# A change to a kernel

A Trainium2 kernel in raw Bass. Each change is traced through the code before it is run; then its result is given, and at the end why.

## The inputs

From the reference program:

~~~python
D_MODEL = 1024
BATCH = 1
SEQ = 256
DEPTH = 2
CHUNK = 64
Q_BLOCK = 128
MLA_HEADS = 8
MLA_Q_LORA = 384
MLA_KV_LORA = 256
MLA_NOPE_DIM = 64
MLA_ROPE_DIM = 32
MLA_V_DIM = 64
ROPE_THETA = 10000.0
SWA_Q_HEADS = 8
SWA_KV_HEADS = 2
SWA_HEAD_DIM = 64
SWA_WINDOW = 128
SWA_WINDOW_CHUNKS = SWA_WINDOW // CHUNK
DENSE_FF = 2816
N_EXPERTS = 8
TOP_K = 2
EXPERT_FF = 3584
N_DENSE = (DEPTH + 1) // 2
N_MOE = DEPTH // 2
N_BRANCHES = 2
RMS_EPS = 1e-6
NEG_INF = -1e30
IN_SIZES = (
    MLA_Q_LORA,
    MLA_KV_LORA,
    MLA_ROPE_DIM,
    SWA_Q_HEADS * SWA_HEAD_DIM,
    SWA_KV_HEADS * SWA_HEAD_DIM,
    SWA_KV_HEADS * SWA_HEAD_DIM,
    N_BRANCHES * D_MODEL,
)
IN_COLS = sum(IN_SIZES)
IN_OFFSETS = [int(v) for v in np.cumsum(IN_SIZES)[:-1]]
kernel_name = "hybrid_mla_swa_sink_moe_streaming"
_drawn_inputs = setup_inputs
def setup_inputs(seed: int = 0) -> dict:
    key = jax.random.key(seed)
    ks = jax.random.split(key, 32)
    f32 = jnp.float32
    def nrm(k, shape, fan_in):
        return jax.random.normal(k, shape, f32) * (fan_in ** -0.5)
    def gain(k, shape):
        return 1.0 + 0.1 * jax.random.normal(k, shape, f32)
    return {
        "x": jax.random.normal(ks[0], (BATCH, SEQ, D_MODEL), f32),
        "g_attn_norm": gain(ks[1], (DEPTH, D_MODEL)),
        "w_in": nrm(ks[2], (DEPTH, D_MODEL, IN_COLS), D_MODEL),
        "b_gate": 0.1 * jax.random.normal(ks[3], (DEPTH, N_BRANCHES * D_MODEL), f32),
        "g_q_norm": gain(ks[4], (DEPTH, MLA_Q_LORA)),
        "w_q_up": nrm(ks[5], (DEPTH, MLA_Q_LORA, MLA_HEADS * (MLA_NOPE_DIM + MLA_ROPE_DIM)), MLA_Q_LORA),
        "g_kv_norm": gain(ks[6], (DEPTH, MLA_KV_LORA)),
        "w_kv_up": nrm(ks[7], (DEPTH, MLA_KV_LORA, MLA_HEADS * (MLA_NOPE_DIM + MLA_V_DIM)), MLA_KV_LORA),
        "sinks": jax.random.normal(ks[8], (DEPTH, SWA_Q_HEADS), f32),
        "w_br_mla": nrm(ks[9], (DEPTH, MLA_HEADS * MLA_V_DIM, D_MODEL), MLA_HEADS * MLA_V_DIM),
        "w_br_swa": nrm(ks[10], (DEPTH, SWA_Q_HEADS * SWA_HEAD_DIM, D_MODEL), SWA_Q_HEADS * SWA_HEAD_DIM),
        "w_out": nrm(ks[11], (DEPTH, D_MODEL, D_MODEL), D_MODEL),
        "g_ffn_norm": gain(ks[12], (DEPTH, D_MODEL)),
        "dense_w_gate": nrm(ks[13], (N_DENSE, D_MODEL, DENSE_FF), D_MODEL),
        "dense_w_up": nrm(ks[14], (N_DENSE, D_MODEL, DENSE_FF), D_MODEL),
        "dense_w_down": nrm(ks[15], (N_DENSE, DENSE_FF, D_MODEL), DENSE_FF),
        "w_router": nrm(ks[16], (N_MOE, D_MODEL, N_EXPERTS), D_MODEL),
        "moe_w_gate": nrm(ks[17], (N_MOE, N_EXPERTS, D_MODEL, EXPERT_FF), D_MODEL),
        "moe_w_up": nrm(ks[18], (N_MOE, N_EXPERTS, D_MODEL, EXPERT_FF), D_MODEL),
        "moe_w_down": nrm(ks[19], (N_MOE, N_EXPERTS, EXPERT_FF, D_MODEL), EXPERT_FF),
        "g_final": gain(ks[20], (D_MODEL,)),
    }
def setup_inputs(seed=0):
    import zlib
    import numpy as np
    out = dict(_drawn_inputs(seed))
    spreads = {}
    factors = {'g_q_norm': 3.485, 'sinks': 2.873}
    for name, (base, spread) in spreads.items():
        noise = np.random.default_rng([zlib.crc32(name.encode()), seed]).standard_normal(out[name].shape)
        drawn = base * np.exp(spread * noise) if base else spread * noise
        out[name] = __import__('jax').numpy.asarray(drawn.astype(out[name].dtype))
    for name, factor in factors.items():
        out[name] = (out[name] * factor).astype(out[name].dtype)
    return out
~~~

## The kernel

This version passes the check below. Parts that the changes do not touch are left out, as marked.

~~~python
from contextlib import ExitStack
import concourse.bass as bass
from concourse import mybir
F32 = mybir.dt.float32
F32R = mybir.dt.float32r
I32 = mybir.dt.int32
ALU = mybir.AluOpType
ACT = mybir.ActivationFunctionType
AX = mybir.AxisListType.X
P = 128
D = 1024
SEQ = 256
NB = SEQ // P
KD = D // P
DEPTH = 2
# ... lines 16 to 21 left out
KQ, KKV = Q_LORA // P, KV_LORA // P
SW_KV, SW_D = 2, 64
FF = 2816
NE = 8
# ... lines 26 to 28 left out
SWA_SCALE = float(SW_D) ** -0.5
# ... lines 30 to 40 left out
S, SE = 3, 4
N = 512
# ... lines 43 to 53 left out
K_IDENT = K_DIST + SEQ
K_BEFORE = K_IDENT + P
K_IOTA = K_BEFORE + P
K_LOWER = K_IOTA + SEQ
K_ROW = K_LOWER + NE * NE
K_KEEP = K_ROW + NB * NE
K_SPARE = K_KEEP + NB * NE
K_ALL = K_SPARE + 2 * NB
SPARE = NE * P
G_LAYER = KD + KQ + KKV + KD
G_ATTN, G_Q, G_KV, G_FFN = 0, KD, KD + KQ, KD + KQ + KKV
# ... lines 65 to 76 left out
def trunk(nc, x, w_in, b_gate, w_q_up, w_kv_up, sinks, w_br_mla, w_br_swa, w_out, dense_w_gate, dense_w_up,
# ... lines 78 to 85 left out
        for c0, n in PROJ:
# ... lines 87 to 121 left out
    UM = len(units)
    assert UM == at[1, "ffn"]
    with ExitStack() as ctx:
        used = [(nc.sbuf_base + 31) // 32 * 32]
        def place(name, shape, dt, offset=None):
            size = 4
            for s in shape[1:]:
                size *= s
            if offset is None:
                offset = used[0]
                used[0] += (size + 31) // 32 * 32
            assert offset + size <= nc.sbuf_usable_end, (name, offset + size)
            return nc.alloc_sbuf_tensor_at(name, shape, dt, offset=offset)
        def sem(name):
            return ctx.enter_context(nc.semaphore(name))
# ... lines 137 to 139 left out
        xs = place("xs", [P, NB, D], F32)
        o_xn = used[0]
        xn = place("xn", [P, NB, D], F32)
# ... lines 143 to 146 left out
        hTh = place("hTh", [P, KD, SEQ], F32R)
        hTl = place("hTl", [P, KD, SEQ], F32R)
# ... lines 149 to 155 left out
        sg = place("sg", [P, 2, N], F32, o_o)
        av = place("av", [P, 2, N], F32, o_o + 4096)
# ... lines 158 to 162 left out
        o_g = used[0]
# ... lines 164 to 167 left out
        heTl = place("heTl", [P, KD, P], F32R, o_g + 4096)
        oe = place("oe", [P, D], F32, o_g + 8192)
        pick = place("pick", [P, NB, P], F32, o_g + 12288)
        cw = place("cw", [P, NB, P], F32, o_g + 13312)
# ... lines 172 to 177 stand in the diff
        o_kT = used[0]
        kT = place("kT", [P, HEADS, SEQ], F32)
        gfin = place("gfin", [P, D], F32, o_kT)
# ... lines 181 to 189 left out
        cst = place("cst", [P, K_ALL], F32)
        gcol = place("gcol", [P, DEPTH * G_LAYER], F32)
        sk = place("sk", [P, DEPTH, HEADS], F32)
        sk_neg = place("sk_neg", [P, DEPTH, HEADS], F32)
        ones = place("ones", [P, P], F32)
        krt = place("krt", [P, 4, NB * HALF], F32)
        st = place("st", [P, 16], F32)
        eps = place("eps", [P, 1], F32)
        nm = place("nm", [P, 2, 4], F32)
        sink_d = place("sink_d", [P, NB, HEADS], F32)
        sink_e = place("sink_e", [P, NB, HEADS], F32)
        sums = place("sums", [P, 2, NB, HEADS], F32)
# ... lines 202 to 210 stand in the diff
        rank = place("rank", [P, NB, NE], F32, o_sx + 1088)
        mask = place("mask", [P, NB, NE], F32, o_sx + 1152)
        lmax = place("lmax", [P, NB], F32, o_sx + 1216)
        pe8 = place("pe8", [P, NB, NE], F32, o_sx + 1248)
        psum8 = place("psum8", [P, NB], F32, o_sx + 1312)
        comb = place("comb", [P, NB, NE], F32, o_sx + 1344)
        pos = place("pos", [P, NB, NE], F32, o_sx + 1408)
        most = place("most", [P, 1], F32, o_sx + 1472)
# ... lines 219 to 228 left out
        A = [ctx.enter_context(nc.psum_tensor(f"A{i}", [P, N], F32)) for i in range(4)]
        T = [ctx.enter_context(nc.psum_tensor(f"T{i}", [P, N], F32)) for i in range(2)]
        DN = [ctx.enter_context(nc.psum_tensor(f"DN{i}", [P, N], F32)) for i in range(2)]
        TB = T + DN
        ident = cst[:, K_IDENT:K_IDENT + P]
        before = cst[:, K_BEFORE:K_BEFORE + P]
        raw_landed = [sem(f"raw_landed{i}") for i in range(R)]
        hi_done = sem("hi_done")
        lo_done = sem("lo_done")
        unit_used = sem("unit_used")
# ... lines 239 to 244 left out
        sink_landed = sem("sink_landed")
        rows_landed = sem("rows_landed")
        sink_negated = sem("sink_negated")
        router_landed = sem("router_landed")
        gfin_landed = sem("gfin_landed")
        bg_landed = [sem(f"bg_landed{i}") for i in range(2)]
        out_landed = sem("out_landed")
        ones_set = sem("ones_set")
        act_own = sem("act_own")
        dve_own = sem("dve_own")
# ... lines 255 to 261 stand in the diff
            return KD * (NORM_AT[n] - 1) + k
        proj_act, proj_dve = layered("proj_act"), layered("proj_dve")
# ... lines 264 to 276 left out
        mg_T, mg_hi, mg_lo = layered("mg_T"), layered("mg_hi"), layered("mg_lo")
        x_added = layered("x_added")
# ... lines 279 to 289 stand in the diff
        zero_set, zero_landed = sem("zero_set"), sem("zero_landed")
        weighed, scattered, he_landed = sem("weighed"), sem("scattered"), sem("he_landed")
        rows_landed_out, weights_known, back_landed = sem("rows_out"), sem("weights_known"), sem("back_landed")
        pool_own = sem("pool_own")
        oe_full, oe_act, oe_dve = sem("oe_full"), sem("oe_act"), sem("oe_dve")
        last_full, last_added, last_squared = sem("last_full"), sem("last_added"), sem("last_squared")
# ... lines 296 to 309 left out
        def split_hi(act, u, e=None):
            n = UNIT if u >= UM else units[u][1] * units[u][2]
            act.wait_ge(raw_landed[u % R], 16 * (u // R + 1) + times(e, 16 * EU // R))
            g = u - UM + times(e, EU) if in_main(u) else None
# ... lines 314 to 320 stand in the diff
        def split_lo(dve, u, e=None):
            n = UNIT if u >= UM else units[u][1] * units[u][2]
            dve.wait_ge(hi_done, u + 1 + times(e, EU))
            hi, lo = split_slot(u, e)
            nc.vector.tensor_tensor(lo[:, :n], raw[:, u % R, :n], hi[:, :n].bitcast(F32), ALU.subtract
                                    ).then_inc(lo_done, 1)
        class Lead:
            def __init__(self, eng, split, first, last, e=None):
                self.eng, self.split, self.next, self.last, self.e = eng, split, first, last, e
            def to(self, u):
                while self.next < min(u, self.last):
                    self.split(self.eng, self.next, self.e)
                    self.next += 1
        def split_tile(u, kk, n, c0=0, width=None, e=None):
            a = kk * n + c0
            b = a + (n if width is None else width)
            hi, lo = split_slot(u, e)
            return hi[:, a:b], lo[:, a:b]
        def product(o, hi, lo, wh, wl, start, stop):
            nc.tensor.matmul(o, hi, wh, start=start, stop=False)
            nc.tensor.matmul(o, hi, wl, start=False, stop=False)
            return nc.tensor.matmul(o, lo, wh, start=False, stop=stop)
# ... lines 343 to 348 left out
        BR = [[A[:2], A[2:]], [DN, T]]
        MB = A[:2] + T
# ... lines 351 to 356 stand in the diff
            if j < DG:
                return [(b, h, [DN, T][b][h]) for b in range(NB) for h in range(2)]
# ... lines 359 to 421 left out
        def _(act):
            own = [0]
            def done(ins):
                own[0] += 1
                ins.then_inc(act_own, 1)
                return own[0]
# ... lines 428 to 431 left out
            def root(n):
                for b in range(NB):
                    v = done(nc.scalar.activation(xn[:, b, :], xs[:, b, :], ACT.Square, accum_out=st[:, b:b + 1]))
                act.wait_ge(act_own, v)
                nc.scalar.activation(st[:, 2:4], st[:, 0:2], ACT.Sqrt, scale=1.0 / D, bias=eps[:]
                                     ).then_inc(norm_root, 1)
            def norm_high(n, gains, fills=range(4)):
                for i in fills:
                    act.wait_ge(norm_T, 4 * (NORM_AT[n] - 2) + i + 1)
                    for kk in range(2):
                        k = 2 * i + kk
                        nc.scalar.activation(hTh[:, k, :], TB[i][:, kk * SEQ:(kk + 1) * SEQ], ACT.Copy,
                                             scale=gcol[:, gains + k:gains + k + 1]).then_inc(norm_hi, 1)
# ... lines 445 to 457 left out
            for l in range(DEPTH):
# ... lines 459 to 560 left out
                for f in range(NF):
# ... lines 562 to 570 left out
                    if f == 4:
                        act.wait_ge(gate_added[l], 4)
# ... lines 573 to 581 stand in the diff
                    act.wait_ge(gate_added[l], 6 + 2 * n)
# ... lines 583 to 586 left out
                for i in range(4):
                    lead.to(at[l, "out"] + (1 if i < 2 else 3))
                    act.wait_ge(mg_T[l], i + 1)
# ... lines 590 to 598 stand in the diff
                    u0 = at[0, "ffn"]
                    for j in range(DG + 1):
# ... lines 601 to 603 left out
                        if j < DG:
                            act.wait_ge(unit_used, u + 2)
# ... lines 606 to 610 left out
                        if j:
                            m = min(N, FF - (j - 1) * N)
                            for b in range(NB):
                                q = NB * (j - 1) + b
                                act.wait_ge(ff_T[0], q + 1)
# ... lines 616 to 629 stand in the diff
                for kk in range(4):
                    k = 4 * i + kk
                    c = G_LAYER + G_FFN + k
                    nc.scalar.activation(heTh[:, k, :], T[i][:, kk * P:(kk + 1) * P], ACT.Copy,
                                         scale=gcol[:, c:c + 1]).then_inc(he_hi, 1)
            def expert(base, n, e, following):
# ... lines 636 to 665 left out
                act.wait_ge(unit_used, base + EU + e * EU)
                nc.scalar.activation(oe[:, 0:N], DN[0][:], ACT.Copy).then_inc(oe_act, 1)
# ... lines 668 to 670 left out
            def last_root():
                nc.scalar.activation(st[:, 14:15], eps[:], ACT.Sqrt)
                for b in range(NB):
                    low, high, below = (st[:, 3 * b + i:3 * b + i + 1] for i in range(3))
# ... lines 675 to 690 stand in the diff
            more = act.value_load(flag[0:1, 0:1], min_val=0, max_val=1)
            with act.If(more < 1):
                last_root()
            with act.Else():
                act.wait_ge(unit_used, UM + NE * EU)
# ... lines 696 to 699 left out
                act.wait_ge(x_added[1], X_AGAIN + 4 * NE)
                last_root()
        @block.vector
        def _(dve):
            own = [0]
            def done(ins):
                own[0] += 1
                ins.then_inc(dve_own, 1)
                return own[0]
            def settle():
                dve.wait_ge(dve_own, own[0])
# ... lines 711 to 722 left out
            def invert(n):
                dve.wait_ge(norm_root, NORM_AT[n])
                nc.vector.reciprocal(st[:, 12:14], st[:, 2:4]).then_inc(norm_inv, 1)
                dve.wait_ge(norm_inv, NORM_AT[n])
            def norm_low(n, gains, fills=range(4)):
                for i in fills:
                    dve.wait_ge(norm_hi, split_of(n, 2 * i + 2))
                    for kk in range(2):
                        k = 2 * i + kk
                        nc.vector.scalar_tensor_tensor(
                            hTl[:, k, :], TB[i][:, kk * SEQ:(kk + 1) * SEQ], gcol[:, gains + k:gains + k + 1],
                            hTh[:, k, :].bitcast(F32), ALU.mult, ALU.subtract).then_inc(norm_lo, 1)
            nc.vector.memset(ones[:], 1.0).then_inc(ones_set, 1)
            nc.vector.memset(eps[:], EPS).then_inc(ones_set, 1)
            for l in range(DEPTH):
# ... lines 738 to 884 left out
                def merged_low(half):
                    for i in range(2 * half, 2 * half + 2):
                        lead.to(at[l, "out"] + (1 if i < 2 else 3))
                        dve.wait_ge(mg_hi[l], i + 1)
                        nc.vector.tensor_tensor(hTl[:, 2 * i:2 * i + 2, :],
                                                MB[i][:].rearrange("p (k t) -> p k t", k=2),
                                                hTh[:, 2 * i:2 * i + 2, :].bitcast(F32), ALU.subtract
                                                ).then_inc(mg_lo[l], 1)
                for kind in range(2):
                    for n in range(2):
# ... lines 895 to 903 stand in the diff
                        dve.wait_ge(gate_ready[l], 4 * n + 4)
# ... lines 905 to 909 left out
                        if kind:
                            dve.wait_ge(gated[l], 4 + 2 * (n + 1))
                            for b in range(NB):
# ... lines 913 to 928 stand in the diff
                        u = u0 + group_at(j)
                        lead.to(u + (4 if j < DG else 1))
# ... lines 931 to 950 left out
                        for g in {0: [], DG - 1: [], DG: [DG - 1, DG]}.get(j, [j]):
                            if g == DG:
                                lead.to(at[1, "in"] + 1)
                            for i, (b, h, bank) in enumerate(down_order(g)):
                                if i == 3:
                                    dve.wait_ge(unit_used, u0 + down_at(g - 1, DG) + (2 if g < DG else m // SEQ))
                                else:
                                    dve.wait_ge(down_done, 3 * (g - 1) + i + 1)
                                c = xs[:, b, h * N:(h + 1) * N]
# ... lines 960 to 1010 stand in the diff
                dve.wait_ge(selected, chosen_before + 1)
                for b in range(NB):
                    nc.vector.tensor_scalar(pick[:, b], cst[:, K_IOTA + turn * P:K_IOTA + (turn + 1) * P],
                                            posc[:, b:b + 1], None, ALU.is_equal).then_inc(picked, 1)
            def weigh(turn, col, chosen_before, placed=False):
                if not placed:
                    nc.vector.tensor_copy(posc[:], pos[:, :, bass.ds(col, 1)].rearrange("p b a -> p (b a)")
                                          ).then_inc(selected, 1)
                nc.vector.tensor_copy(combc[:], comb[:, :, bass.ds(col, 1)].rearrange("p b a -> p (b a)")
                                      ).then_inc(selected, 1)
                dve.wait_ge(selected, chosen_before + (1 if placed else 2))
                for b in range(NB):
                    nc.vector.tensor_scalar(cw[:, b], cst[:, K_IOTA + turn * P:K_IOTA + (turn + 1) * P],
                                            posc[:, b:b + 1], combc[:, b:b + 1], ALU.is_equal, ALU.mult
                                            ).then_inc(weighed, 1)
# ... lines 1026 to 1039 left out
            def add_spread(b, banks, full, value, added):
                for h in range(2):
                    dve.wait_ge(full, value + h)
                    c = xs[:, b, h * N:(h + 1) * N]
                    nc.vector.tensor_tensor(c, banks[h][:], c, ALU.add).then_inc(added, 1)
            def expert(base, n, e, following):
                ahead = Lead(dve, split_lo, base, base + EU + (S if following else 0), e)
                ahead.next += S
                for j in range(EG + 1):
                    u = base + group_at(j)
                    ahead.to(u + (5 if j < EG else 2))
                    if j:
# ... lines 1052 to 1059 stand in the diff
                        dve.wait_ge(silu_done[1], EG * n + j + 1 + e * EG)
                        nc.vector.tensor_tensor(av[:, j % 2], A[2 + j % 2][:], sg[:, j % 2], ALU.mult
# ... lines 1062 to 1067 left out
                ahead.to(base + EU + S)
                if n == 0 and e:
# ... lines 1070 to 1079 stand in the diff
                dve.wait_ge(x_added[1], X_AGAIN)
                for b in range(NB):
                    add_spread(b, A[2 * b:], last_full, 2 * b + 1, last_added)
            def last_rows():
                dve.wait_ge(gfin_landed, 16)
                for b in range(NB):
                    dve.wait_ge(norm_root, NORM_AT[4] + b)
                    nc.vector.reciprocal(st[:, 12 + b:13 + b], st[:, 8 + b:9 + b]).then_inc(norm_inv, 1)
                    dve.wait_ge(norm_inv, NORM_AT[4] + b)
                    nc.vector.scalar_tensor_tensor(gout[:, b, :], xs[:, b, :], st[:, 12 + b:13 + b], gfin[:],
                                                   ALU.mult, ALU.mult).then_inc(rows_ready, 1)
            more = dve.value_load(flag[0:1, 0:1], min_val=0, max_val=1)
            with dve.If(more < 1):
                last_adds()
                last_rows()
# ... lines 1095 to 1102 stand in the diff
                    expert(UM + NE * EU, NE, e, False)
                    for b in range(NB):
                        add_spread(b, DN, oe_full, 2 * b + 1 + e * 4, x_added[1])
                dve.wait_ge(x_added[1], X_AGAIN + 4 * NE)
                last_rows()
        @block.tensor
        def _(pe):
            def turn_x(n, x_there, halves):
                for i in range(4):
                    if i % 2 == 0:
                        pe.wait_ge(x_there, halves[i // 2])
                    for kk in range(2):
                        for b in range(NB):
                            k = 2 * i + kk
                            last = nc.tensor.transpose(TB[i][:, (kk * NB + b) * P:(kk * NB + b + 1) * P],
                                                       xs[:, b, k * P:(k + 1) * P], ident)
                    last.then_inc(norm_T, 1)
# ... lines 1120 to 1132 left out
            def stir(count):
                for i in range(count):
                    nc.tensor.matmul(A[3][:, 0:P], ones[:], ones[:], start=True, stop=True)
# ... lines 1136 to 1150 left out
            for l in range(DEPTH):
# ... lines 1152 to 1308 left out
                def projected(n, half):
                    pe.wait_ge(mg_lo[l], 2 * half + 2)
                    columns(at[l, "out"] + 2 * half + n, 4 * half, 4, KD, N, hTh, hTl, OUT[n])
# ... lines 1312 to 1321 left out
                projected(0, 0)
# ... lines 1323 to 1332 stand in the diff
                        n = min(N, FF - j * N)
                        u = u0 + group_at(j)
                        if j < DG:
                            if j:
                                pe.wait_ge(silu_done[0], NB * j)
                            for h in range(2):
                                pe.wait_ge(norm_lo, split_of(2, 4 * (h + 1)))
# ... lines 1340 to 1357 left out
                        if j:
# ... lines 1359 to 1361 left out
                            for r in range(kt // 2):
                                pe.wait_ge(lo_done, ud + r + 1)
                                for i, (b, h, bank) in enumerate(down_order(j)):
                                    for kk in range(2):
                                        k = 2 * r + kk
                                        wh, wl = split_tile(ud + r, kk, D, h * N, N)
                                        last = product(bank[:], aTh[:, b, k, :], aTl[:, b, k, :], wh, wl,
                                                       k == 0, k == kt - 1)
                                    if i == 3:
# ... lines 1371 to 1398 stand in the diff
                    k = 4 * i + kk
                    for b in range(NB):
                        last = nc.tensor.matmul(T[i][:, kk * P:(kk + 1) * P], xn[:, b, k * P:(k + 1) * P],
# ... lines 1402 to 1413 left out
            def expert(base, n, e, following):
                def products(u, h, bank):
                    pe.wait_ge(lo_done, u + 1 + e * EU)
                    for kk in range(4):
                        k = 4 * h + kk
# ... lines 1419 to 1431 stand in the diff
                        pe.wait_ge(ff_ready[1], EG * n + j + e * EG)
# ... lines 1433 to 1436 left out
                        if following and j == EG:
                            pe.wait_ge(he_lo, 8 * n + 12 + e * 8)
# ... lines 1439 to 1456 left out
                    if j:
# ... lines 1458 to 1462 left out
                        for i in range(2):
                            pe.wait_ge(lo_done, ud + i + 1 + e * EU)
                            for kk in range(2):
                                k = 2 * i + kk
                                for h in range(2):
                                    wh, wl = split_tile(ud + i, kk, D, h * N, N, e)
                                    last = product(DN[h][:], aTh[:, q, k, :], aTl[:, q, k, :], wh, wl,
                                                   j == 1 and k == 0, j == EG and k == 3)
                            last.then_inc(unit_used, 1)
# ... lines 1472 to 1479 stand in the diff
            pe.wait_ge(oe_dve, NE)
# ... lines 1481 to 1494 left out
        def _(pool):
# ... lines 1496 to 1508 left out
            def done(ins):
                own[0] += 1
                ins.then_inc(pool_own, 1)
            def settle():
                pool.wait_ge(pool_own, own[0])
# ... lines 1514 to 1529 left out
            for r in range(2):
# ... lines 1531 to 1537 left out
                done(pool.tensor_tensor(row_sum[:], row_sum[:], spare, ALU.add))
                settle()
# ... lines 1540 to 1545 stand in the diff
                                            xn[:, b, :], None).then_inc(scattered, 16)
# ... lines 1547 to 1552 stand in the diff
                of_turn(r, row_out, row_sum[:])
                done(pool.tensor_copy(slot_out[:, r, :], row_sum[:]))
                of_turn(r, kept_comb, back_w[:, r, :])
            pool.sem_inc(weights_known, 1)
# ... lines 1557 to 1632 left out
~~~

## The check

Each version is built for the chip and then run in the instruction-level simulator with its race detector on. The run must end, and the outputs must be finite and agree with the reference within bounds. A version can fail by a data race, a semaphore race, a deadlock, NaN or inf, wrong values, a read of memory that it has not written, or a refusal by the build. The simulator fills memory that was never written with NaN and refuses most reads of bytes that still belong to an earlier tile. The race detector takes semaphore waits and drains, with what follows from them, as order. Queue order serves between TensorE's matmuls and transposes, except in the row-tile case below; on another engine it does not order a compute instruction's write after an earlier compute instruction's read, whatever the distance. It also counts as data races, when nothing orders them, two engines on one PSUM bank and 32-partition quadrant, reads included; two matmuls from different row tiles of one tiling mode into one bank and quadrant; and two Pool instructions in which different Q7 cores both read or both write the same 16 partitions, the cores being counted from each operand's start partition. A wait on an engine's compute instruction covers its earlier compute instructions. Most reads of SBUF or PSUM bytes last written under another tensor's name are refused, padding included.

## Change 1, to the kernel above

~~~diff
--- before.py
+++ after.py
@@ -172,6 +172,7 @@
         cwT = place("cwT", [P, SEQ], F32, o_g + 14336)
         gout = place("gout", [P, NB, D], F32, o_g)
         xT = place("xT", [P, KD + KD * SEQ], F32, o_g)
+        xf = place("xf", [P, 2, NB, 4, P], F32, o_g)
         o_qT = used[0]
         qT = place("qT", [P, HEADS, SEQ], F32)
         back = [place(f"back{b}", [P, 2, D], F32, o) for b, o in enumerate((o_pj, o_qT))]
@@ -202,9 +203,7 @@
         rsum = place("rsum", [P, HEADS], F32)
         on = place("on", [P, N], F32)
         wr = place("wr", [P, KD, NE], F32)
-        wrh = place("wrh", [P, KD, NE], F32R)
-        wrl = place("wrl", [P, KD, NE], F32R)
-        lgT = place("lgT", [P, SEQ], F32, o_kT + 4096)
+        wrg = place("wrg", [P, KD, NE], F32)
         lg = place("lg", [P, NB, NE], F32, o_sx)
         above = place("above", [P, NB, NE, NE], F32, o_sx + 64)
         ties = place("ties", [P, NB, NE, NE], F32, o_sx + 576)
@@ -255,7 +254,7 @@
         def layered(name):
             return [sem(f"{name}{l}") for l in range(DEPTH)]
         norm_root, norm_inv = sem("norm_root"), sem("norm_inv")
-        NORM_AT = {0: 1, 2: 2, 1: 3, 3: 4, 4: 5}
+        NORM_AT = {0: 1, 2: 2, 1: 3, 3: 4, 4: 6}
         rows_ready = sem("rows_ready")
         norm_T, norm_hi, norm_lo = sem("norm_T"), sem("norm_hi"), sem("norm_lo")
         def split_of(n, k):
@@ -279,11 +278,12 @@
         silu_done, ff_ready = layered("silu_done"), layered("ff_ready")
         ff_T, ff_hi, ff_lo = layered("ff_T"), layered("ff_hi"), layered("ff_lo")
         down_done = sem("down_done")
-        wr_hi, wr_lo = sem("wr_hi"), sem("wr_lo")
-        logits_done, logits_out, logits_T = sem("logits_done"), sem("logits_out"), sem("logits_T")
+        wr_gained, half_out = sem("wr_gained"), sem("half_out")
+        turned_out = sem("turned_out")
+        logits_done = sem("logits_done")
         mask_ready, counted = sem("mask_ready"), sem("counted")
         lmax_ready, lexp_done = sem("lmax_ready"), sem("lexp_done")
-        routed, selected = sem("routed"), sem("selected")
+        routed, selected, comb_ready = sem("routed"), sem("selected"), sem("comb_ready")
         picked, gathered = sem("picked"), sem("gathered")
         he_hi, he_lo = sem("he_hi"), sem("he_lo")
         cw_T, cw_out = sem("cw_T"), sem("cw_out")
@@ -314,7 +314,7 @@
             if g is not None and g >= SE:
                 act.wait_ge(unit_used, UM + g - SE + 1)
             elif g == S:
-                act.wait_ge(logits_done, 1)
+                act.wait_ge(unit_used, UM)
             elif u >= S:
                 act.wait_ge(unit_used, u - S + 1 + times(e, EU))
             nc.scalar.activation(split_slot(u, e)[0][:, :n], raw[:, u % R, :n], ACT.Copy).then_inc(hi_done, 1)
@@ -351,6 +351,7 @@
         KV = [A[:2], DN]
         QB = T + A[:2]
         OUT = [DN, A[2:]]
+        COUNTS = [A[2]] + DN
         def turned(j, b):
             return T[b] if j < DG else A[2 + b]
         def down_order(j):
@@ -573,9 +574,6 @@
                         bias_chunk(l, 3)
                 lead.to(at[l, "br"] + 3)
                 probs_out(NF - 1)
-                if l == 1:
-                    act.wait_ge(router_landed, 16)
-                    nc.scalar.activation(wrh[:], wr[:], ACT.Copy).then_inc(wr_hi, 1)
                 for n in range(2):
                     if n:
                         o_high(3)
@@ -590,9 +588,9 @@
                     nc.scalar.activation(hTh[:, 2 * i:2 * i + 2, :], MB[i][:].rearrange("p (k t) -> p k t", k=2),
                                          ACT.Copy).then_inc(mg_hi[l], 1)
                 lead.to(at[l, "ffn"] + 2)
-                norm_high(2 + l, l * G_LAYER + G_FFN)
-                root(2 + l)
                 if l == 0:
+                    norm_high(2, G_FFN)
+                    root(2)
                     lead.to(at[0, "ffn"] + 4)
                     act.wait_ge(norm_inv, NORM_AT[2])
                 if l == 0:
@@ -616,14 +614,41 @@
                                 nc.scalar.activation(aTh[:, b, :m // P, :],
                                                      turned(j, b)[:, :m].rearrange("p (k t) -> p k t", t=P),
                                                      ACT.Copy).then_inc(ff_hi[0], 1)
+            def square_half(b, h, x_there, value):
+                act.wait_ge(x_there, value)
+                nc.scalar.activation((sg, av)[h][:, b, :], xs[:, b, h * N:(h + 1) * N], ACT.Square,
+                                     accum_out=st[:, 3 * b + h:3 * b + h + 1]).then_inc(last_squared, 1)
+            def root_of(b, squares):
+                low, high, below = (st[:, 3 * b + i:3 * b + i + 1] for i in range(3))
+                act.wait_ge(last_squared, squares)
+                nc.scalar.activation(below, low, ACT.Identity, scale=1.0 / D, bias=eps[:]).then_inc(last_squared, 1)
+                act.wait_ge(last_squared, squares + 1)
+                nc.scalar.activation(st[:, 8 + b:9 + b], high, ACT.Sqrt, scale=1.0 / D, bias=below
+                                     ).then_inc(norm_root, 1)
+            def turned_rows(h, b):
+                act.wait_ge(norm_T, 4 * (NORM_AT[3] - 2) + 2 * h + b + 1)
+                nc.scalar.activation(xf[:, h, b].rearrange("p k t -> p (k t)"), TB[2 * h + b][:], ACT.Copy
+                                     ).then_inc(turned_out, 1)
+            def scaled_rows(b):
+                act.wait_ge(norm_inv, NORM_AT[3] + b)
+                nc.scalar.activation(xn[:, b, :], xs[:, b, :], ACT.Copy, scale=st[:, 12 + b:13 + b]
+                                     ).then_inc(rows_ready, 1)
             first = Lead(act, split_hi, UM, UM + S)
             first.to(UM + 1)
-            act.wait_ge(logits_done, 1)
-            nc.scalar.activation(lgT[0:NE, :], A[0][0:NE, :SEQ], ACT.Copy).then_inc(logits_out, 1)
-            act.wait_ge(lmax_ready, 1)
+            nc.scalar.activation(st[:, 14:15], eps[:], ACT.Sqrt)
+            first.to(UM + 2)
             for b in range(NB):
-                nc.scalar.activation(pe8[:, b, :], lg[:, b, :], ACT.Exp, bias=lmax[:, b:b + 1]
-                                     ).then_inc(lexp_done, 1)
+                square_half(b, 0, x_added[1], b + 1)
+            for b in range(NB):
+                turned_rows(0, b)
+            square_half(0, 1, x_added[1], 3)
+            turned_rows(1, 0)
+            root_of(0, 3)
+            turned_rows(1, 1)
+            square_half(1, 1, x_added[1], 4)
+            root_of(1, 5)
+            for b in range(NB):
+                scaled_rows(b)
             first.to(UM + S)
             def tokens_high(i, n, e):
                 act.wait_ge(gathered, 2 * n + i + 1 + e * 2)
@@ -675,16 +700,20 @@
                     act.wait_ge(last_added, 2 * b + 1)
                     nc.scalar.activation(xn[:, b, :N], xs[:, b, :N], ACT.Square, accum_out=low
                                          ).then_inc(last_squared, 1)
-                    act.wait_ge(last_squared, 3 * b + 1)
+                    act.wait_ge(last_squared, 6 + 3 * b + 1)
                     nc.scalar.activation(below, low, ACT.Identity, scale=1.0 / D, bias=eps[:]
                                          ).then_inc(last_squared, 1)
                     act.wait_ge(last_added, 2 * b + 2)
                     nc.scalar.activation(xn[:, b, N:], xs[:, b, N:], ACT.Square, accum_out=high
                                          ).then_inc(last_squared, 1)
-                    act.wait_ge(last_squared, 3 * b + 3)
+                    act.wait_ge(last_squared, 6 + 3 * b + 3)
                     nc.scalar.activation(st[:, 8 + b:9 + b], high, ACT.Sqrt, scale=1.0 / D, bias=below
                                          ).then_inc(norm_root, 1)
             head(0, 0)
+            for b in range(NB):
+                act.wait_ge(lmax_ready, 1)
+                nc.scalar.activation(pe8[:, b, :], lg[:, b, :], ACT.Exp, bias=lmax[:, b:b + 1], scale=st[:, 12 + b:13 + b]
+                                     ).then_inc(lexp_done, 1)
             for e in range(NE):
                 expert(UM, 0, e, e < NE - 1)
             act.wait_ge(routed, 1)
@@ -895,9 +924,10 @@
                         if kind == 0 and n == 1:
                             o_low(3)
                         if l == 1 and kind == n == 0:
-                            dve.wait_ge(wr_hi, 1)
-                            nc.vector.tensor_tensor(wrl[:], wr[:], wrh[:].bitcast(F32), ALU.subtract
-                                                    ).then_inc(wr_lo, 1)
+                            dve.wait_ge(router_landed, 16)
+                            c = G_LAYER + G_FFN
+                            nc.vector.tensor_tensor(wrg[:], wr[:], gcol[:, c:c + KD].unsqueeze(2).broadcast_to(
+                                [P, KD, NE]), ALU.mult).then_inc(wr_gained, 1)
                         u = at[l, "br"] + 2 * kind + n
                         lead.to(u + (2 if kind else 3))
                         dve.wait_ge(unit_used, u + 1)
@@ -913,16 +943,22 @@
                                 nc.vector.tensor_tensor(mg[:, b, c], mg[:, b, c], gates[:, 2 + n, b, :], ALU.add
                                                         ).then_inc(merged[l], 1)
                             merged_low(n)
+                first = Lead(dve, split_lo, UM, UM + S)
                 for n in range(2):
                     u = at[l, "out"] + 2 + n
                     lead.to(u + 3)
-                    dve.wait_ge(unit_used, u + 1)
+                    if l:
+                        first.to(UM + n + 1)
                     for b in range(NB):
+                        if l and n and b == 0:
+                            dve.wait_ge(half_out, 1)
+                        else:
+                            dve.wait_ge(unit_used, u + 1)
                         c = xs[:, b, n * N:(n + 1) * N]
                         nc.vector.tensor_tensor(c, OUT[n][b][:], c, ALU.add).then_inc(x_added[l], 1)
-                norm_low(2 + l, l * G_LAYER + G_FFN)
-                invert(2 + l)
                 if l == 0:
+                    norm_low(2, G_FFN)
+                    invert(2)
                     u0 = at[0, "ffn"]
                     for j in range(DG + 1):
                         n = min(N, FF - j * N)
@@ -960,51 +996,59 @@
                                 dve.wait_ge(x_added[0], 4 * g)
                                 nc.vector.tensor_tensor(c, bank[:], c, ALU.add).then_inc(x_added[0], 1)
                     dve.wait_ge(x_added[0], X_DENSE)
+            def invert_block(b):
+                dve.wait_ge(norm_root, NORM_AT[3] + b)
+                nc.vector.reciprocal(st[:, 12 + b:13 + b], st[:, 8 + b:9 + b]).then_inc(norm_inv, 1)
+            lower = cst[:, K_LOWER:K_ROW].rearrange("p (e f) -> p e f", e=NE)
+            def rank_block(b):
+                dve.wait_ge(logits_done, b + 1)
+                done(nc.vector.tensor_copy(lg[:, b], A[b][:, :NE]))
+                settle()
+                other = lg[:, b].unsqueeze(1).broadcast_to([P, NE, NE])
+                this = lg[:, b].unsqueeze(2).broadcast_to([P, NE, NE])
+                done(nc.vector.tensor_tensor(ties[:, b], other, this, ALU.is_equal))
+                done(nc.vector.tensor_tensor(above[:, b], other, this, ALU.is_gt))
+                settle()
+                done(nc.vector.tensor_tensor(ties[:, b], ties[:, b], lower, ALU.mult))
+                settle()
+                done(nc.vector.tensor_tensor(above[:, b], above[:, b], ties[:, b], ALU.add))
+                settle()
+                done(nc.vector.tensor_reduce(rank[:, b], above[:, b], AX, ALU.add))
+                settle()
+                nc.vector.tensor_scalar(mask[:, b], rank[:, b], 2.0, None, ALU.is_lt).then_inc(mask_ready, 1)
+            def first_pick(b):
+                dve.wait_ge(counted, b + 1)
+                done(nc.vector.scalar_tensor_tensor(pos[:, b], COUNTS[b][:, :NE], 1.0, mask[:, b],
+                                                    ALU.add, ALU.mult))
+                settle()
+                nc.vector.tensor_scalar(pick[:, b], cst[:, K_IOTA + 1:K_IOTA + 1 + P], pos[:, b, 0:1], None,
+                                        ALU.is_equal).then_inc(picked, 1)
+            invert_block(0)
             for b in range(NB):
-                nc.vector.tensor_scalar(xn[:, b, :], xs[:, b, :], st[:, 12 + b:13 + b], None, ALU.mult
-                                        ).then_inc(rows_ready, 1)
-            first = Lead(dve, split_lo, UM, UM + S)
-            first.to(UM + 1)
-            dve.wait_ge(logits_T, 1)
+                rank_block(b)
+            invert_block(1)
+            dve.wait_ge(mask_ready, NB)
             for b in range(NB):
-                done(nc.vector.tensor_scalar(lg[:, b], A[1][:, b * NE:(b + 1) * NE], st[:, 12 + b:13 + b], None,
-                                             ALU.mult))
-            settle()
+                first_pick(b)
             done(nc.vector.tensor_reduce(lmax[:], lg[:], AX, ALU.max))
             settle()
-            nc.vector.tensor_scalar(lmax[:], lmax[:], -1.0, None, ALU.mult).then_inc(lmax_ready, 1)
-            for b in range(NB):
-                other = lg[:, b].unsqueeze(1).broadcast_to([P, NE, NE])
-                this = lg[:, b].unsqueeze(2).broadcast_to([P, NE, NE])
-                done(nc.vector.tensor_tensor(above[:, b], other, this, ALU.is_gt))
-                done(nc.vector.tensor_tensor(ties[:, b], other, this, ALU.is_equal))
+            done(nc.vector.scalar_tensor_tensor(lmax[:], lmax[:], -1.0, st[:, 12:14], ALU.mult, ALU.mult))
+            done(nc.vector.tensor_scalar(pos[:], pos[:], -1.0, None, ALU.add))
+            dve.wait_ge(counted, NB + 1)
+            done(nc.vector.tensor_reduce(most[:], COUNTS[NB][:, :NE], AX, ALU.max))
             settle()
-            lower = cst[:, K_LOWER:K_ROW].rearrange("p (e f) -> p e f", e=NE)
-            for b in range(NB):
-                done(nc.vector.tensor_tensor(ties[:, b], ties[:, b], lower, ALU.mult))
-            settle()
-            done(nc.vector.tensor_tensor(above[:], above[:], ties[:], ALU.add))
-            settle()
-            done(nc.vector.tensor_reduce(rank[:], above[:], AX, ALU.add))
-            settle()
-            nc.vector.tensor_scalar(mask[:], rank[:], 2.0, None, ALU.is_lt).then_inc(mask_ready, 1)
-            dve.wait_ge(mask_ready, 1)
-            dve.wait_ge(lexp_done, NB)
-            done(nc.vector.tensor_tensor(pe8[:], pe8[:], mask[:], ALU.mult))
-            settle()
-            done(nc.vector.tensor_reduce(psum8[:], pe8[:], AX, ALU.add))
-            settle()
-            done(nc.vector.reciprocal(psum8[:], psum8[:]))
-            settle()
-            done(nc.vector.tensor_tensor(comb[:], pe8[:], psum8[:].unsqueeze(2).broadcast_to([P, NB, NE]), ALU.mult))
-            dve.wait_ge(counted, 1)
-            cnt = A[2][:, :NB * NE].rearrange("p (b e) -> p b e", b=NB)
-            done(nc.vector.scalar_tensor_tensor(pos[:], cnt, 1.0, mask[:], ALU.add, ALU.mult))
-            done(nc.vector.tensor_reduce(most[:], A[2][:, NB * NE:NB * NE + NE], AX, ALU.max))
-            settle()
-            done(nc.vector.tensor_scalar(pos[:], pos[:], -1.0, None, ALU.add))
+            nc.vector.sem_inc(lmax_ready, 1)
             nc.vector.tensor_scalar(flag[:], most[:], float(P), None, ALU.is_gt).then_inc(routed, 1)
-            settle()
+            def combine():
+                dve.wait_ge(lexp_done, NB)
+                done(nc.vector.tensor_tensor(pe8[:], pe8[:], mask[:], ALU.mult))
+                settle()
+                done(nc.vector.tensor_reduce(psum8[:], pe8[:], AX, ALU.add))
+                settle()
+                done(nc.vector.reciprocal(psum8[:], psum8[:]))
+                settle()
+                nc.vector.tensor_tensor(comb[:], pe8[:], psum8[:].unsqueeze(2).broadcast_to([P, NB, NE]), ALU.mult
+                                        ).then_inc(comb_ready, 1)
             def choose(turn, col, chosen_before):
                 nc.vector.tensor_copy(posc[:], pos[:, :, bass.ds(col, 1)].rearrange("p b a -> p (b a)")
                                       ).then_inc(selected, 1)
@@ -1052,8 +1096,10 @@
                         dve.wait_ge(ff_hi[1], EG * n + j + e * EG)
                         nc.vector.tensor_tensor(aTl[:, (j - 1) % 2], T[(j - 1) % 2][:].rearrange("p (k t) -> p k t", k=4),
                                                 aTh[:, (j - 1) % 2].bitcast(F32), ALU.subtract).then_inc(ff_lo[1], 1)
+                    if n == 0 and e == 0 and j == 0:
+                        combine()
                     if n == 0 and e == NE - 2 and j == EG - 2:
-                        weigh(0, NE - 1, 1)
+                        weigh(0, NE - 1, 0)
                     if j < EG:
                         ahead.to(u + (7 if j < EG - 1 else 6))
                         dve.wait_ge(unit_used, u + 4 + e * EU)
@@ -1070,10 +1116,9 @@
                     dve.wait_ge(rows_landed_out, 16 * e)
                 dve.wait_ge(unit_used, base + EU + e * EU)
                 nc.vector.tensor_copy(oe[:, N:], DN[1][:]).then_inc(oe_dve, 1)
-            choose(0, 0, 0)
-            first.to(UM + S)
             for i in range(2):
                 tokens_low(i, 0, 0)
+            first.to(UM + S)
             for e in range(NE):
                 expert(UM, 0, e, e < NE - 1)
             def last_adds():
@@ -1095,8 +1140,8 @@
             with dve.Else():
                 last_adds()
                 with dve.Fori(0, NE) as e:
-                    choose(1, e, 3 + e * 2)
-                    weigh(1, e, 4 + e * 2, True)
+                    choose(1, e, 2 + e * 2)
+                    weigh(1, e, 3 + e * 2, True)
                     Lead(dve, split_lo, UM + NE * EU, UM + NE * EU + S, e).to(UM + NE * EU + S)
                     for i in range(2):
                         tokens_low(i, NE, e)
@@ -1323,10 +1368,10 @@
                 turn_merged(1)
                 projected(1, 0)
                 projected(0, 1)
-                projected(1, 1)
-                turn_x(2 + l, x_added[l], (2, 4))
-                pe.wait_ge(norm_lo, split_of(2 + l, 4))
                 if l == 0:
+                    projected(1, 1)
+                    turn_x(2, x_added[0], (2, 4))
+                    pe.wait_ge(norm_lo, split_of(2, 4))
                     u0 = at[0, "ffn"]
                     pe.wait_ge(x_added[0], 4)
                     for j in range(DG + 1):
@@ -1371,28 +1416,49 @@
                                         last.then_inc(unit_used, 1)
                                     elif k == kt - 1:
                                         last.then_inc(down_done, 1)
-            pe.wait_ge(norm_lo, split_of(3, KD))
-            pe.wait_ge(wr_lo, 1)
-            for k in range(KD):
-                last = product(A[0][0:NE, :SEQ], wrh[:, k, :], wrl[:, k, :], hTh[:, k, :], hTl[:, k, :],
-                               k == 0, k == KD - 1)
-            last.then_inc(logits_done, 1)
-            stir(6)
-            pe.wait_ge(logits_out, 1)
+            def last_projected(b, kks):
+                for kk in kks:
+                    wh, wl = split_tile(UM - 1, kk, N)
+                    last = product(OUT[1][b][:], hTh[:, 4 + kk, b * P:(b + 1) * P], hTl[:, 4 + kk, b * P:(b + 1) * P],
+                                   wh, wl, False, kk == 3)
+                return last
+            def turn_rows(h, b):
+                for kk in range(4):
+                    k = 4 * h + kk
+                    last = nc.tensor.transpose(TB[2 * h + b][:, kk * P:(kk + 1) * P], xs[:, b, k * P:(k + 1) * P], ident)
+                last.then_inc(norm_T, 1)
+            def logits(h, b):
+                pe.wait_ge(turned_out, 2 * h + b + 1)
+                for kk in range(4):
+                    k = 4 * h + kk
+                    last = nc.tensor.matmul(A[b][:, :NE], xf[:, h, b, kk], wrg[:, k], start=k == 0, stop=k == KD - 1)
+                if h:
+                    last.then_inc(logits_done, 1)
+            pe.wait_ge(lo_done, UM)
+            last_projected(0, range(4)).then_inc(half_out, 1)
+            pe.wait_ge(x_added[1], 2)
             for b in range(NB):
-                last = nc.tensor.transpose(A[1][:, b * NE:(b + 1) * NE], lgT[0:NE, b * P:(b + 1) * P],
-                                           ident[0:NE, 0:NE])
-            last.then_inc(logits_T, 1)
-            stir(16)
+                turn_rows(0, b)
+            last_projected(1, range(2))
+            pe.wait_ge(x_added[1], 3)
+            turn_rows(1, 0)
+            last_projected(1, range(2, 4)).then_inc(unit_used, 1)
+            pe.wait_ge(wr_gained, 1)
+            logits(0, 0)
+            logits(1, 0)
+            pe.wait_ge(x_added[1], 4)
+            turn_rows(1, 1)
+            logits(0, 1)
+            logits(1, 1)
             pe.wait_ge(mask_ready, 1)
-            nc.tensor.matmul(A[2][:, 0:NE], before, mask[:, 0, :], start=True, stop=True)
-            nc.tensor.matmul(A[2][:, NE:2 * NE], ones[:], mask[:, 0, :], start=True, stop=False)
-            nc.tensor.matmul(A[2][:, NE:2 * NE], before, mask[:, 1, :], start=False, stop=True)
-            nc.tensor.matmul(A[2][:, 2 * NE:3 * NE], ones[:], mask[:, 0, :], start=True, stop=False)
-            nc.tensor.matmul(A[2][:, 2 * NE:3 * NE], ones[:], mask[:, 1, :], start=False, stop=True
-                             ).then_inc(counted, 1)
-            stir(6)
-            pe.wait_ge(routed, 1)
+            c0, c1, call = (bank[:, :NE] for bank in COUNTS)
+            nc.tensor.matmul(c0, before, mask[:, 0, :], start=True, stop=True).then_inc(counted, 1)
+            stir(4)
+            nc.tensor.matmul(c1, ones[:], mask[:, 0, :], start=True, stop=False)
+            pe.wait_ge(mask_ready, 2)
+            nc.tensor.matmul(c1, before, mask[:, 1, :], start=False, stop=True).then_inc(counted, 1)
+            nc.tensor.matmul(call, ones[:], mask[:, 0, :], start=True, stop=False)
+            nc.tensor.matmul(call, ones[:], mask[:, 1, :], start=False, stop=True).then_inc(counted, 1)
             def gather(i, n, e):
                 pe.wait_ge(picked, 2 * spreads(n, e))
                 for kk in range(4):
@@ -1419,13 +1485,14 @@
                         wh, wl = split_tile(u, kk, N, e=e)
                         last = product(bank[:], heTh[:, k, :], heTl[:, k, :], wh, wl, k == 0, k == KD - 1)
                     last.then_inc(unit_used, 1)
-                pe.wait_ge(he_lo, 8 * n + 8 + e * 8)
                 for j in range(EG + 1):
                     u = base + group_at(j)
                     if j < EG:
                         if j >= 2:
                             pe.wait_ge(silu_done[1], EG * n + j - 1 + e * EG)
                         for h in range(2):
+                            if j == 0:
+                                pe.wait_ge(he_lo, 8 * n + 4 * h + 4 + e * 8)
                             products(u + h, h, A[j % 2])
                     if j:
                         q = (j - 1) % 2
@@ -1472,8 +1539,9 @@
             def head(n, e):
                 for i in range(2):
                     gather(i, n, e)
+            for b in range(NB):
+                pe.wait_ge(rows_ready, b + 1)
             head(0, 0)
-            stir(6)
             for e in range(NE):
                 expert(UM, 0, e, e < NE - 1)
             pe.wait_ge(oe_act, NE)
@@ -1540,6 +1608,7 @@
                 done(pool.tensor_copy(slot_in[:, r, :], row_sum[:]))
                 settle()
             pool.wait_ge(zero_landed, 16)
+            pool.wait_ge(rows_ready, NB)
             for r in range(2):
                 for b in range(NB):
                     pool.indirect_dma_start(by_slot, bass.IndirectOffsetOnAxis(ap=slot_in[:, r, b:b + 1], axis=0),
@@ -1547,6 +1616,7 @@
             done(pool.tensor_tensor(kept[:], fit[:], table(K_KEEP), ALU.mult))
             settle()
             done(pool.tensor_tensor(row_out[:], row[:], kept[:], ALU.mult))
+            pool.wait_ge(comb_ready, 1)
             done(pool.tensor_tensor(kept_comb[:], comb[:], kept[:], ALU.mult))
             settle()
             for r in range(2):
~~~

### Trace

1. Hunks in order.
- `xf` [P,2,NB,4,P] is placed at `o_g`. `wrh`, `wrl` and `lgT` go; `wrg` (F32) comes.
- `NORM_AT[4]` goes from 5 to 6. New semaphores: `wr_gained`, `half_out`, `turned_out`, `comb_ready`.
- `split_hi` at `g == S` waits on `unit_used >= UM`.
- `COUNTS = [A[2], DN[0], DN[1]]`.
- ACT: the `wrh` copy goes; norm 3 is replaced by `square_half`, `turned_rows`, `root_of`, `scaled_rows`; the `last_squared` waits gain 6; the Exp moves after `head(0, 0)`.
- DVE: `wrg` product; split waits before the `x_added[1]` adds; `invert_block`, `rank_block`, `first_pick`, `combine`; the `selected` constants drop by 1.
- PE: `last_projected`, `turn_rows` into TB, `logits` into A[0] and A[1], counts into COUNTS, `he_lo` waits per half, `rows_ready` waits.
- Pool: waits on `rows_ready` and `comb_ready`.

2. Counts.
- `norm_root` stands at 3 after norms 0, 2, 1. `root_of(0)` gives 4 and `root_of(1)` gives 5, matching `invert_block`'s `NORM_AT[3] + b`. `last_root` gives 6 and 7, matching `NORM_AT[4] + b`. `norm_inv` runs 4, 5, 6, 7 likewise.
- `norm_T`: norm 0 makes no `turn_x` increment under the formula `4*(NORM_AT-2)`, so norms 2 and 1 give 8. `turn_rows` in the order (0,0), (0,1), (1,0), (1,1) gives 9 to 12, and `turned_rows` waits for 8+2h+b+1.
- `last_squared`: squares give 1, 2, 3; `root_of(0,3)` adds 4 and waits 4; the fourth square gives 5; `root_of(1,5)` adds 6. The offset 6 fits.
- `selected`: `weigh(0, NE-1, 0)` adds 2 and waits 2; `choose(1,e,2+2e)` waits 3+2e; `weigh(1,e,3+2e,True)` waits 4+2e.
- `picked`: `first_pick` twice replaces the two increments of `choose(0,0,0)`.
- `unit_used`: one increment for unit UM-1, giving UM, as `projected(1,1)` gave.

3. Is there a wait cycle? PE: `lo_done >= UM`, `half_out`, then `x_added[1] >= 2`. DVE at n=0 runs `first.to(UM+1)`, needing `hi_done >= UM+1`; ACT's `lead.to(at[1,"ffn"]+2)` and `first.to(UM+1)` supply it, gated by `unit_used >= UM-2`. At n=1 unit UM+1 is gated by `unit_used >= UM-1`, which `projected(0,1)` gives. `first.to(UM+S)` on ACT needs UM, given before the logits. ACT's `scaled_rows(1)` needs `invert_block(1)`, which follows `rank_block(1)`, which needs `logits(1,1)`, which needs `turned_out >= 4`; `turned_rows(1,1)` precedes `root_of(1,5)`. No cycle forms.

4. PSUM banks, with TB = T0, T1, DN0, DN1.
- `turn_rows(0,b)` writes T0 and T1, last read as MB[2:] by `merged_low`; `projected(0,1)` waited `mg_lo >= 4`, and DVE's read followed `mg_hi`.
- `turn_rows(1,0)` writes DN0, read as OUT[0][0] by add 1; PE waited `x_added[1] >= 3`. DN1 follows the wait for 4.
- Add 3 reads A[2] after `half_out` while PE writes T0, T1 and A[3]: distinct banks. Add 4 reads A[3] after `unit_used >= UM`.
- The A[3] group stays open across transposes into DN0, another bank, so its written-bits survive.
- `logits` writes A[0] and A[1], also MB banks, closed by `mg_lo`. `rank_block(0)` reads A[0] while PE writes DN1 and A[1].
- `c0` in A[2]: its reader, add 3, is covered by `x_added[1] >= 4`. `c1` in DN0 and `call` in DN1: ACT's copies are covered by `turned_out >= 3` and `>= 4`. `first_pick(0)` reads A[2] while `stir(4)` writes A[3].
- Do later PE writes meet DVE's reads of COUNTS? `picked >= 2` covers A[2] and DN0. The `most` reduce of DN1 precedes `tokens_low` on DVE, and PE waits `he_lo` before any expert product; a wait covers the engine's earlier instructions.
- `products(u+0, 0, A[0])` after `he_lo >= 4` follows `rank_block`'s read in the same way.

5. `xf` is 2·2·4·128·4 = 8192 bytes at `o_g`, over `gates`, the region of `heTh` (offset left out) and `heTl`. ACT's first write follows `norm_T >= 9`, hence `x_added[1] >= 2`, hence DVE's gate reads. PE reads are under the name `xf`, each after its `turned_out` count. `heTh` is written after `gathered`, a later PE instruction than the logits. `pick` at +12288 lies outside `xf`.

6. `st` columns. `square_half` accumulates into 0, 3, 1, 4; `below` is 2 and 5; roots go to 8 and 9. Earlier readers of 0 to 3 finished before `norm_inv` of norm 1, ahead of DVE's adds. `root_of` reads are each behind `last_squared`. The dummy Sqrt into `st[:,14:15]` has no printed reader. `scaled_rows(b)` reads 12+b after `norm_inv`. DVE's `scalar_tensor_tensor(lmax, lmax, -1.0, st[:,12:14])` reads its own reciprocals: column 13 is written by `invert_block(1)`, and the later `settle()` waits on DVE instructions issued after it, which covers it.

7. `sg` and `av` at `o_o` take the squares as scratch; the writes follow `x_added[1]`, which follows the branch projections. The owners of `o_o` are left out. The Silu later writes `sg` after `unit_used` waits that follow `rows_ready`, an ACT instruction later than the squares.

8. DVE order in the routing. `rank_block` settles between each dependent pair. `dve.wait_ge(mask_ready, NB)` precedes the `mask` reads. Does `tensor_scalar(pos[:], pos[:], -1.0)` overwrite `pos[:,1,0:1]` while `first_pick(1)`'s `pick` instruction reads it? The `lmax` reduce is issued after that instruction and `settle()` waits for it, so the read is covered. A later `settle()`, after the `most` reduce, precedes `sem_inc(lmax_ready, 1)`, so the bare increment follows the finished `lmax`; `flag` reads `most` after it too. Pool's use of `pos` rests on a wait in lines left out; `routed` still fires after `pos` is final.

9. Moved readers. `xn` is now written by ACT; PE waits `rows_ready` for 1 and 2, and Pool waits for NB. `comb` is read by Pool after `comb_ready`; DVE's `weigh` at e=6 comes after many self-covering waits such as `rows_landed_out` and PE round trips through `ff_lo`. `combine` waits `lexp_done >= 2`; ACT issues the Exps after `head(0,0)` without needing anything from inside `expert`. `lmax_ready` is raised before `tokens_low`.

10. Values. Logits are x·(g∘wr), unscaled; the inverse rms is positive, so ranks and ties keep their order. Exp computes s·lg − s·max with `scale=st[:,12+b]` and bias `lmax`. `pos` before the shift is (count+1)·mask; `first_pick` compares it with iota from `K_IOTA+1`, which holds 1 to 128 if iota counts from 0 as `choose` uses it, so slot j matches count j and 0 matches nothing. Counts: `c1` = total of block 0 plus prefix of block 1; `call` = total.

11. Legality. The logits matmul has fp32 operands, [128,128] stationary and [128,8] moving, output 8 fp32 columns. DVE instructions take one PSUM input each. All SBUF inputs start at partition 0. SBUF use shrinks by one router tile; semaphores: four go and four come.

12. Weighing. No count disagrees, no cycle forms and no unordered pair shows in the printed lines. The riskiest new access is the in-place shift of `pos` behind `first_pick`, closed by the `settle()` after the `lmax` reduce; next is `c1` into DN0, closed by `pe.wait_ge(turned_out, 2*h+b+1)`. The forecast is a pass, with a race in the left-out aliasing as the main risk.

Verdict before the run: it passes the check (chance of passing: 66 in 100).

### Result

The version passed the check. It also gave the right result on a Trainium2 chip.

## Why change 1 passed

A near version failed with a data race:

~~~text
PsumBankConflict: PSUM bank conflict (core 0): DVE READ(A2) and the earlier PE WRITE(A2) both use PSUM bank 2, partitions 0-31, and nothing orders them: the earlier instruction is PE instruction #2578 and engine DVE is only synchronized with PE instructions through #2570.
Prior Instruction I-8937 :  PE Matmult out=[dt.float32@A2_set+16:[[512, 128], [1, 8]]] in=[dt.float32@mask_114_set+8:[[16, 128], [1, 8]], dt.float32@ones_98_set:[[128, 128], [1, 128]]] start_tensor_calc=False stop_tensor_calc=True tile_size=(128, 128) tile_position=(0, 0)  update:S[counted]++1
[cut]
~~~

From that version to this one:

~~~diff
--- before.py
+++ after.py
@@ -352,4 +352,5 @@
         QB = T + A[:2]
         OUT = [DN, A[2:]]
+        COUNTS = [A[2]] + DN
         def turned(j, b):
             return T[b] if j < DG else A[2 + b]
@@ -1018,5 +1019,5 @@
             def first_pick(b):
                 dve.wait_ge(counted, b + 1)
-                done(nc.vector.scalar_tensor_tensor(pos[:, b], A[2][:, b * NE:(b + 1) * NE], 1.0, mask[:, b],
+                done(nc.vector.scalar_tensor_tensor(pos[:, b], COUNTS[b][:, :NE], 1.0, mask[:, b],
                                                     ALU.add, ALU.mult))
                 settle()
@@ -1035,5 +1036,5 @@
             done(nc.vector.tensor_scalar(pos[:], pos[:], -1.0, None, ALU.add))
             dve.wait_ge(counted, NB + 1)
-            done(nc.vector.tensor_reduce(most[:], A[2][:, NB * NE:NB * NE + NE], AX, ALU.max))
+            done(nc.vector.tensor_reduce(most[:], COUNTS[NB][:, :NE], AX, ALU.max))
             settle()
             nc.vector.sem_inc(lmax_ready, 1)
@@ -1451,5 +1452,5 @@
             logits(1, 1)
             pe.wait_ge(mask_ready, 1)
-            c0, c1, call = (A[2][:, i * NE:(i + 1) * NE] for i in range(3))
+            c0, c1, call = (bank[:, :NE] for bank in COUNTS)
             nc.tensor.matmul(c0, before, mask[:, 0, :], start=True, stop=True).then_inc(counted, 1)
             stir(4)
~~~

The rule comes from the Trainium skill, "PSUM — Partial Sum Buffer": two engines on one bank and quadrant collide even on disjoint columns, so a semaphore must guard the bank, not the address. The check counts the same pair as a race.

The change releases each count separately: `counted` reaches 1 after `c0`, 2 after `c1`, 3 after `call`, and `first_pick(b)` waits only for `b + 1`. PE goes on writing `c1` and `call` while DVE reads an earlier count. `COUNTS = [A[2]] + DN` keeps this right, since each count has its own bank.

In the near version all three were slices of `A[2]`. The message names the PE write `A2_set+16` from `ones` and `mask_114_set+8`, with `update:S[counted]++1`: the last `call` matmul, at column 2·8 = 16. The DVE side is cut. It is likely `first_pick(0)`, whose wait for 1 covers only the `c0` matmul: #2570 to #2578 is 8 instructions, matching `stir(4)`, two `c1` and two `call` matmuls. Before the change the shared `A[2]` was safe because `counted` rose once, on the last matmul.

The new banks are free in time: `logits` waited `turned_out` for 3 and 4, covering ACT's copies out of `DN[0]` and `DN[1]`.

The trace in hindsight. Step 4 decided it: it placed `c0`, `c1` and `call` in A[2], DN0 and DN1 and closed the earlier readers. It did not test PE's `c1` and `call` writes against `first_pick`'s reads, the pair that separate banks close, and step 12 ranked the `pos` shift as riskier.

Step 11's "four go and four come" holds: `wr_hi`, `wr_lo`, `logits_out` and `logits_T` go; `wr_gained`, `half_out`, `turned_out` and `comb_ready` come; `logits_done` is kept.

Steps 2 (norm 0's `norm_T`), 5, 7, 8 and 10 rested on left-out lines. The pass settles the aliasing at `o_g` and `o_o` and Pool's wait for `pos` under the checker.

To carry over. When a change splits one completion increment into several so that a reader starts early on PSUM results, check every matmul issued after the awaited one: none may write the bank and quadrant being read, even in other columns, unless it is ordered after that read.
